# A change to a kernel

A Trainium2 kernel in Tile. Each change is traced through the code before it is run; then its result is given, and at the end why.

## The inputs

From the reference program:

~~~python
D_MODEL = 1024
BATCH = 1
SEQ = 512
DEPTH = 2
N_MIXERS = 2
DN_HEADS = 8
DN_HEAD_DIM = 128
DN_INNER = DN_HEADS * DN_HEAD_DIM
DN_CONV = 4
DN_CHUNK = 64
DN_IN_COLS = 4 * DN_INNER + 2 * DN_HEADS
CV_WIDTH = 31
MEM_LEN = 256
XA_HEADS = 4
XA_HEAD_DIM = D_MODEL // XA_HEADS
D_FF = 4 * D_MODEL
N_DN_LAYERS = (DEPTH + 1) // 2
N_CV_LAYERS = DEPTH // 2
RMS_EPS = 1e-6
LN_EPS = 1e-5
kernel_name = "hybrid_deltanet_conformer_xattn_trunk"
_drawn_inputs = setup_inputs
def setup_inputs(seed: int = 0) -> dict:
    key = jax.random.key(seed)
    ks = jax.random.split(key, 32)
    f32 = jnp.float32
    def nrm(k, shape, scale):
        return jax.random.normal(k, shape, f32) * scale
    def gain(k, shape):
        return 1.0 + 0.02 * jax.random.normal(k, shape, f32)
    dt = jax.random.uniform(ks[6], (N_DN_LAYERS, DN_HEADS), f32, 1e-3, 1e-1)
    return {
        "x": jax.random.normal(ks[0], (BATCH, SEQ, D_MODEL), f32),
        "mem": jax.random.normal(ks[1], (BATCH, MEM_LEN, D_MODEL), f32),
        "dn_norm": gain(ks[2], (N_DN_LAYERS, D_MODEL)),
        "dn_w_in": nrm(ks[3], (N_DN_LAYERS, D_MODEL, DN_IN_COLS), D_MODEL ** -0.5),
        "dn_w_conv": nrm(ks[4], (N_DN_LAYERS, DN_CONV, 3 * DN_INNER), DN_CONV ** -0.5),
        "dn_a_log": jnp.log(jax.random.uniform(ks[5], (N_DN_LAYERS, DN_HEADS), f32, 1.0, 16.0)),
        "dn_dt_bias": dt + jnp.log(-jnp.expm1(-dt)),
        "dn_out_norm": gain(ks[7], (N_DN_LAYERS, DN_HEAD_DIM)),
        "dn_w_out": nrm(ks[8], (N_DN_LAYERS, DN_INNER, D_MODEL), DN_INNER ** -0.5),
        "cv_norm": gain(ks[9], (N_CV_LAYERS, D_MODEL)),
        "cv_w_pw1": nrm(ks[10], (N_CV_LAYERS, D_MODEL, 2 * D_MODEL), D_MODEL ** -0.5),
        "cv_b_pw1": nrm(ks[11], (N_CV_LAYERS, 2 * D_MODEL), 0.02),
        "cv_w_dw": nrm(ks[12], (N_CV_LAYERS, CV_WIDTH, D_MODEL), CV_WIDTH ** -0.5),
        "cv_b_dw": nrm(ks[13], (N_CV_LAYERS, D_MODEL), 0.02),
        "cv_ln_g": gain(ks[14], (N_CV_LAYERS, D_MODEL)),
        "cv_ln_b": nrm(ks[15], (N_CV_LAYERS, D_MODEL), 0.02),
        "cv_w_pw2": nrm(ks[16], (N_CV_LAYERS, D_MODEL, D_MODEL), D_MODEL ** -0.5),
        "cv_b_pw2": nrm(ks[17], (N_CV_LAYERS, D_MODEL), 0.02),
        "xa_norm": gain(ks[18], (DEPTH, D_MODEL)),
        "xa_mem_norm": gain(ks[19], (DEPTH, D_MODEL)),
        "xa_w_q": nrm(ks[20], (DEPTH, D_MODEL, D_MODEL), D_MODEL ** -0.5),
        "xa_w_kv": nrm(ks[21], (DEPTH, D_MODEL, 2 * D_MODEL), D_MODEL ** -0.5),
        "xa_w_o": nrm(ks[22], (DEPTH, D_MODEL, D_MODEL), D_MODEL ** -0.5),
        "mlp_norm": gain(ks[23], (DEPTH, D_MODEL)),
        "mlp_w_up": nrm(ks[24], (DEPTH, D_MODEL, D_FF), D_MODEL ** -0.5),
        "mlp_w_down": nrm(ks[25], (DEPTH, D_FF, D_MODEL), D_FF ** -0.5),
        "final_norm": gain(ks[26], (D_MODEL,)),
    }
def setup_inputs(seed=0):
    import zlib
    import numpy as np
    out = dict(_drawn_inputs(seed))
    spreads = {}
    factors = {'dn_norm': 2.832,
     'dn_out_norm': 4.828,
     'cv_norm': 7.231,
     'cv_b_pw1': 7.209,
     'cv_b_dw': 3.95,
     'cv_ln_g': 6.89,
     'cv_ln_b': 7.95,
     'cv_b_pw2': 4.931,
     'xa_norm': 8.0,
     'xa_mem_norm': 8.0,
     'final_norm': 2.812}
    for name, (base, spread) in spreads.items():
        noise = np.random.default_rng([zlib.crc32(name.encode()), seed]).standard_normal(out[name].shape)
        drawn = base * np.exp(spread * noise) if base else spread * noise
        out[name] = __import__('jax').numpy.asarray(drawn.astype(out[name].dtype))
    for name, factor in factors.items():
        out[name] = (out[name] * factor).astype(out[name].dtype)
    return out
~~~

## The kernel

This version passes the check below. Parts that the changes do not touch are left out, as marked.

~~~python
from contextlib import ExitStack, nullcontext
import concourse.bass as bass
import concourse.tile as tile
from concourse import mybir
from concourse.masks import make_identity
from concourse._compat import with_exitstack
F32 = mybir.dt.float32
F32R = mybir.dt.float32r
AF = mybir.ActivationFunctionType
ALU = mybir.AluOpType
AX = mybir.AxisListType
P = 128
# ... lines 13 to 19 left out
OFF = {n: 8 * i for i, n in enumerate(_VECS)}
# ... lines 21 to 31 left out
def tile_trunk(ctx, tc, xT, memT, x_d, mem_d, prm_d, adt_d, bdw_d, tap_d, fin_d, w_ab, w_kq, w_v, w_z, w_dno, w_pw1, w_pw2,
# ... lines 33 to 45 left out
    def slot(dt=F32, s="u", shape=(P, NT)):
        return up.tile(list(shape), dt, tag="u", name=nm(s))
    def psum(s="ps"):
        return psp.tile([P, NT], F32, tag="ps", name=nm(s))
# ... lines 50 to 66 left out
    def c4(t):
        return t.rearrange("p (c i) -> p c i", c=4)
# ... lines 69 to 157 left out
    for kind, gq in DN_ORDER:
# ... lines 159 to 179 left out
    ws = {"next": 0, "split": 0, "load": 1, "raw": {0: raw0}, "hl": {}}
    def raw_tile(s="raw"):
        return wp.tile([P, 1024], F32, tag="raw", name=nm(s), bufs=RAWB)
    def wload():
        u = ws["load"]
        ws["load"] += 1
# ... lines 186 to 190 left out
        ws["raw"][u] = raw
# ... lines 192 to 194 left out
    def wsplit():
        u = ws["split"]
        ws["split"] += 1
        while ws["load"] <= need[u]:
            wload()
        (kind, i, *j), hf = order[u]
        raw = combos7(i, j[0], hf) if kind == "dn7" else ws["raw"].pop(need[u])
        h = wp.tile([P, 1024], F32R, tag="wh", name=nm("wh"), bufs=NW)
        lo = wp.tile([P, 1024], F32R, tag="wl", name=nm("wl"), bufs=NW)
        first = ws.pop("mg", None) if u != 4 else ws["rb"]
        with tc.issue_after(first.ins) if first else nullcontext():
            ins = [act.copy(h, raw)]
# ... lines 207 to 210 left out
        if not gp:
            ws["ins"] = ins[1]
        if u < 4:
            tc.keep_in_program_order(ins[1])
        ws["hl"][u] = (h, lo)
        if kind == "dn7":
            after7(i, j[0], hf)
    def wnext(key, hf):
        i = ws["next"]
        assert order[i] == (key, hf), (order[i], key, hf)
        while ws["load"] <= need[min(i + NRAW + 1 + 2 * (order[i][0][0] in ("up", "dn7")), len(order) - 1)]:
            wload()
        while ws["split"] < min(i + (NW if i > 2 else (1, 2, 2)[i]), len(order)):
            wsplit()
        ws["next"] += 1
        return ws["hl"].pop(i)
    T7 = {}
    def combos7(layer, g, u):
# ... lines 229 to 231 left out
        t = ws["raw"].pop(need[u + base7[layer, g]])
# ... lines 233 to 241 left out
        pe.matmul(ps, wh, xh, start=first, stop=False)
        pe.matmul(ps, wh, xl, start=False, stop=False)
        pe.matmul(ps, wl, xh, start=False, stop=last)
    def wk(w, k):
        c = slice(k * P, (k + 1) * P)
        return w[0][:, c], w[1][:, c]
    def proj(w, xs, ps, k0=0, k1=KT, inside=None):
# ... lines 249 to 259 left out
    def proj_moving(w, hf, q, xs, pss, cs_=None):
        for c, ps in enumerate(pss):
            if cs_ is not None and c not in cs_:
                continue
            cs = slice(c * P, (c + 1) * P)
            for kk in range(2):
                k = q * 4 + hf * 2 + kk
                xh, xl = xs[k]
                s = slice(kk * 512, (kk + 1) * 512)
# ... lines 269 to 271 left out
    def split(src, s):
        h = slot(F32R, s + "h")
        act.copy(h, src)
# ... lines 275 to 278 left out
    def run(mains, sides):
        last = max(int(k[0]) for k in sides) + 1
        for i in range(max(len(mains), last)):
            low = ws.get("ins")
# ... lines 283 to 294 left out
        def at(self, i, rank, f, *a):
            self.setdefault((i, rank), []).append(lambda: f(*a))
# ... lines 297 to 301 left out
    class Norm:
# ... lines 303 to 307 left out
        def parts(self, t, h, pin=lambda i: i):
            xh = slot(F32R, "xh")
            pin(act.activation(xh, h, AF.Copy, scale=pc(self.g, t)))
# ... lines 311 to 330 left out
        def stat(self):
# ... lines 332 to 335 left out
            act.activation(sd, ps, AF.Sqrt, bias=eps_rms, scale=1.0 / 1024)
            self.rb = slot(s="rb")
            dve.reciprocal(self.rb, sd)
        def stat_tok(self, ss):
            sd = small(4, "sd")
            tc.keep_in_program_order(act.activation(sd, ss, AF.Sqrt, bias=eps_rms, scale=1.0 / 1024))
            self.tok = small(4, "rstd")
            dve.reciprocal(self.tok, sd)
        def spread(self):
# ... lines 345 to 347 left out
            ws["rb"] = act.copy(self.rb, ps2)
            tc.keep_in_program_order(ws["rb"])
# ... lines 350 to 353 left out
    class DeltaNet:
        def __init__(self, norm):
# ... lines 356 to 361 left out
            for s in ("DtM", "KT", "Kt", "Ai", "QT", "BT", "U", "VT", "VB", "Z", "OG", "ps", "M"):
# ... lines 363 to 369 left out
        def gates(self):
# ... lines 371 to 388 left out
            act.activation(e1, abt[:, 0:32], AF.Exp, scale=-1.0)
# ... lines 390 to 415 left out
        def decay_const(self, gq):
            if gq == 0:
# ... lines 418 to 423 left out
                pool.tensor_copy(c4(self.R)[64:128], over_i(ind)[64:128])
            self.L[gq] = slot(F32R, "L")
            pool.tensor_copy(c4(self.L[gq])[0:64], over_i(headm[:, 4 * gq:4 * gq + 4])[0:64])
        def decay_sums(self):
# ... lines 428 to 430 left out
            act.copy(v, ps[:, 0:P])
            for a in (1, 3):
                rs = slice(32 * a, 32 * a + 32)
                tt(dve, v[rs], ps[rs, 0:P], v[rs].bitcast(F32), ALU.subtract)
            urgent.append(tt(dve, c4(self.R)[0:64], over_c(v.bitcast(F32))[0:64], over_i(ind)[0:64], ALU.mult))
        def decay_in(self, gq):
            urgent.append(stt(c4(self.L[gq])[64:128], over_c(self.V.bitcast(F32))[64:128], -1.0,
                over_i(headm[:, 4 * gq:4 * gq + 4])[64:128], ALU.mult, ALU.mult))
        def decay(self, hs):
            if 0 in hs:
# ... lines 441 to 445 left out
            for h in hs:
# ... lines 447 to 449 left out
                act.activation(dt, ps, AF.Relu, scale=-1.0)
                act.activation(dt, dt, AF.Exp, scale=-1.0)
                pool.affine_select(out=c4(dt), in_=c4(dt), pattern=[[0, 4], [1, P]], compare_op=ALU.is_ge, fill=0.0,
# ... lines 453 to 459 left out
        def conv_taps(self, raw, ti, npool):
            w = [pc("w_conv", ti * 4 + j) for j in range(4)]
            a = slot(s="cva")
            act.activation(a, raw[:, 0:512], AF.Copy, scale=w[0])
            for j in range(1, 4):
                if j <= npool:
                    b = slot(s="cvq")
                    act.activation(b, raw[:, j:j + 512], AF.Copy, scale=w[j])
# ... lines 468 to 475 left out
        def ev_k(self, h):
            self.M["k", h] = self.conv_raw(self.ps.pop(("k", h)))
        def tap_k(self, h):
            self.KT[h] = self.conv_taps(self.M.pop(("k", h)), 8 + h, CONV_K)
        def ev_q(self, h):
            self.M["q", h] = self.conv_raw(self.ps.pop(("q", h)))
        def tap_q(self, h):
            self.M["q", h] = self.conv_taps(self.M["q", h], h, CONV_Q)
        def k2(self, h):
            hc = slice(h * 4, h * 4 + 4)
# ... lines 486 to 490 left out
            psg = psum("G")
            for c in range(4):
                cs = slice(c * P, (c + 1) * P)
                pe.matmul(psg[:, cs], kT[:, cs], kT[:, cs], start=True, stop=True)
            sqk = slot(s="sqk")
            act.activation(sqk, ps, AF.Square)
            kt = slot(s="kt")
            act.copy(kt, ps)
            self.Kt[h] = kt
            bt0 = self.BT[h] = slot(s="bt")
            tt(dve, bt0, psg, self.DtM[h], ALU.mult)
            ssk = small(4)
            dve.tensor_reduce(out=ssk, in_=c4(sqk), op=ALU.add, axis=AX.X)
            ts(dve, self.sek[:, hc], ssk, EPS, ALU.add)
            rk = small(4)
            dve.reciprocal(rk, self.sek[:, hc])
            tt(dve, self.s_all[:, hc], rk, self.beta[:, hc], ALU.mult)
            tt(pool, c4(bt0), c4(bt0), over_i(self.s_all[:, hc]), ALU.mult)
        def q2(self, h):
            hc = slice(h * 4, h * 4 + 4)
            kT, qT = self.KT[h], self.M.pop(("q", h))
            ps = psum("ai")
            for c in range(4):
                cs = slice(c * P, (c + 1) * P)
                pe.matmul(ps[:, cs], kT[:, cs], qT[:, cs], start=True, stop=True)
            ai = self.DtM.pop(h)
            tt(dve, ai, ps, ai, ALU.mult)
            self.Ai[h] = ai
            self.QT[h] = qT
        def q3(self, h):
            ps, sq = psum("qt"), slot(s="sqq")
            for c in range(4):
                cs = slice(c * P, (c + 1) * P)
                pe.transpose(ps[:, cs], self.QT[h][:, cs], ident)
            for c in range(4):
                cs = slice(c * P, (c + 1) * P)
                act.activation(sq[:, cs], ps[:, cs], AF.Square, accum_out=self.ssq[:, 4 * h + c:4 * h + c + 1])
        def norm_q(self, gq):
            v = self.ssq[:, 16 * gq:16 * gq + 16]
            ts(dve, v, v, EPS, ALU.add, EPS * P, ALU.mult)
        def fs_in(self, h):
            gq, bt, n = h // 4, c4(self.BT[h]), h % 4 * 4
            if gq not in self.DB:
                self.DB[gq] = fsp.tile([P, 1024], F32, tag="fs", name=nm("DB"))
                pool.memset(self.DB[gq], 0.0)
            db = self.DB[gq].rearrange("p (i n) -> p i n", n=32)
            for b in range(4):
                bs = slice(32 * b, 32 * b + 32)
                (dve.tensor_copy if gq else act.copy)(db[bs, :, n:n + 4], bt[bs, :, bs].rearrange("p c i -> p i c"))
        def fs_begin(self, gq):
            X = fsp.tile([P, 1024], F32, tag="fs", name=nm("X"))
            pool.memset(X, 0.0)
            pool.memset(X[:, 0:1024:33], 1.0)
            FT = fsp.tile([P, 1024], F32, tag="fs", name=nm("FT"))
            dve.transpose(out=FT, in_=self.DB.pop(gq))
            self.fs[gq] = FT, X
        def fs_steps(self, gq, j0, j1):
            B3, X3 = [t.rearrange("p (i j) -> p i j", j=32) for t in self.fs[gq]]
            for j in range(j0, min(j1, 31)):
                n, w = 31 - j, j + 1
                tmp = slot(s="fst")
                t3 = tmp[:, 0:n * w].rearrange("p (i j) -> p i j", j=w)
                tt(dve, t3, B3[:, w:32, j:w].to_broadcast([P, n, w]),
                   X3[:, j:w, 0:w].to_broadcast([P, n, w]), ALU.mult)
                tt(dve, X3[:, w:32, 0:w], X3[:, w:32, 0:w], t3, ALU.subtract)
        def fs_end(self, gq):
            t = fsp.tile([P, 1024], F32, tag="fs", name=nm("UB"))
            dve.transpose(out=t, in_=self.fs[gq][-1])
            self.fs[gq] = t.rearrange("p (i n) -> p n i", n=32)
        def mg_pre(self, h):
            u0 = slot(s="u0")
            pool.memset(u0, 0.0)
            self.M[h] = u0, self.BT.pop(h)
        def mg_a(self, h):
            (u0, bt), n = self.M[h], slice(h % 4 * 4, h % 4 * 4 + 4)
            for b in range(4):
                bs = slice(32 * b, 32 * b + 32)
                (act.copy if b % 2 else dve.tensor_copy)(c4(u0)[bs, :, bs], self.fs[h // 4][bs, n, :])
            x0 = slot(s="x0")
            dve.transpose(out=x0, in_=u0)
            self.M[h] = u0, x0, bt
        def mg_w(self, hs):
            ps = psum("mg").rearrange("p (i c x) -> p i c x", i=4, c=4)
            w = slot(s="w").rearrange("p (i c x) -> p i c x", i=4, c=4)
            for i in range(2):
                for c in range(4):
                    for j in range(2):
                        u0, x0, bt = self.M[hs[2 * j + i]]
                        for r in (32, 96):
                            o = r - 32 * j
                            pe.matmul(ps[o:o + 32, 2 * j + i, c, :], bt[:, c * P + r:c * P + r + 32],
                                      c4(x0)[:, c, r - 32:r], start=True, stop=True)
            for j in range(2):
                ij = slice(2 * j, 2 * j + 2)
                for r in (32, 96):
                    o = r - 32 * j
                    if r == 32:
                        self.w = act.activation(w[r:r + 32, ij], ps[o:o + 32, ij], AF.Copy, scale=-1.0)
                    else:
                        ts(dve, w[r:r + 32, ij], ps[o:o + 32, ij], -1.0, ALU.mult)
# ... lines 591 to 632 stand in the diff
        def tap_v(self, h):
            self.VT[h] = self.conv_taps(self.M.pop(("v", h)), 16 + h, CONV_V[h])
        def norm_k(self, gq):
            hs = slice(16 * gq, 16 * gq + 16)
            tt(dve, self.sdec[:, hs], self.s_all[:, hs], self.egd[:, 32 + 16 * gq:48 + 16 * gq], ALU.mult)
            for a, b in ((self.s_neg, self.s_all), (self.sdec_neg, self.sdec)):
                act.activation(a[:, hs], b[:, hs], AF.Copy, scale=-1.0)
        def root_k(self, gq):
            hs = slice(16 * gq, 16 * gq + 16)
            tc.keep_in_program_order(act.activation(self.nk[:, hs], self.sek[:, hs], AF.Sqrt))
        def v2(self, gq, c, heads=(0, 1, 2, 3)):
            if 0 in heads:
                self.ps["vt", c] = psum("vt")
            ps = self.ps["vt", c]
            for i in heads:
                pe.transpose(ps[:, i * P:(i + 1) * P], self.VT[4 * gq + i][:, c * P:(c + 1) * P], ident)
            if 3 not in heads:
                return
            vb = slot(s="vb")
            tt(dve, c4(vb), c4(ps), over_i(hcv(self.nk, gq, c)), ALU.mult)
            self.VB[gq, c] = vb
        def mm_z(self, gq, u, half):
            q, hf = u // 2, u % 2
            if u == 0 and half == 0:
                self.ps["z"] = [psum("z") for _ in range(4)]
            if half == 0:
                self.M["wz"] = wnext(("z", gq * 2 + q), hf)
            proj_moving(self.M["wz"], hf, q, self.xs, self.ps["z"], (0, 1) if half == 0 else (2, 3))
        def ev_z(self, gq):
            for c in range(4):
                z = slot(s="z")
                act.activation(z, self.ps["z"][c], AF.Silu, scale=self.tok[:, c:c + 1])
                self.Z[gq, c] = z
        def rec(self, gq, c, step):
            cs = slice(c * P, (c + 1) * P)
            hs = [(i, 4 * gq + i, slice(i * P, (i + 1) * P)) for i in range(4)]
            egl = self.egd[:, 0:32]
            M = self.M
            def egt(h):
                return self.egd[:, 64 + 4 * h + c:65 + 4 * h + c]
            if step == 0:
                r = self.VB[gq, c]
                if c > 0:
                    ps = psum("kS")
                    for i, h, isl in hs:
                        pe.matmul(ps[:, isl], self.KT[h][:, cs], self.S[gq][:, isl], start=True, stop=True)
                    r = slot(s="r")
                    for i, h, isl in hs:
                        urgent.append(stt(r[:, isl], ps[:, isl], egt(h), self.VB[gq, c][:, isl], ALU.mult, ALU.subtract))
                    if c < 3:
                        Se = slot(s="Se")
                        for i, h, isl in hs:
                            act.activation(Se[:, isl], self.S[gq][:, isl], AF.Copy, scale=egl[:, 4 * h + c:4 * h + c + 1])
                        M["Se"] = Se
                M["r"] = r
            elif step == 1:
                ps = psum("vn")
                for i, h, isl in hs:
                    pe.matmul(ps[:, isl], self.U[h][:, cs], M["r"][:, isl], start=True, stop=True)
                if c < 3:
                    M["vnd"] = vnd = slot(s="vnd")
                    urgent.append(tt(dve, c4(vnd), c4(ps), over_i(hcv(self.sdec_neg if c else self.sdec, gq, c)), ALU.mult))
                M["vn"] = vn = slot(s="vn")
                for i, h, isl in hs:
                    act.activation(vn[:, isl], ps[:, isl], AF.Copy,
                                   scale=(self.s_neg if c else self.s_all)[:, 4 * h + c:4 * h + c + 1])
            else:
                S0 = self.S[gq]
                if c < 3:
                    ps = psum("S")
                    for i, h, isl in hs:
                        pe.matmul(ps[:, isl], self.Kt[h][:, cs], M["vnd"][:, isl], start=True, stop=True)
                    S1 = slot(s="S")
                    if c == 0:
                        act.copy(S1, ps)
                    else:
                        urgent.append(tt(dve, S1, M["Se"], ps, ALU.add))
                    self.S[gq] = S1
                o = None
                if c > 0:
                    ps = psum("qS")
                    for i, h, isl in hs:
                        pe.matmul(ps[:, isl], self.QT[h][:, cs], S0[:, isl], start=True, stop=True)
                    o = slot(s="oq")
                    for i, h, isl in hs:
                        act.activation(o[:, isl], ps[:, isl], AF.Copy, scale=egt(h))
                pso = psum("o")
                for i, h, isl in hs:
                    pe.matmul(pso[:, isl], self.Ai[h][:, cs], M["vn"][:, isl], start=True, stop=True)
                M["o", gq, c] = pso, o
        def o_gate(self, gq, c):
            pso, o = self.M.pop(("o", gq, c))
# ... lines 725 to 727 left out
            if c == 0:
                self.M["ms", gq] = small(16)
            sq = slot(s="osq")
            for i in range(4):
                isl = slice(i * P, (i + 1) * P)
                act.activation(sq[:, isl], pso[:, isl], AF.Square, accum_out=self.M["ms", gq][:, 4 * c + i:4 * c + i + 1])
# ... lines 734 to 736 left out
        def o_norm(self, gq):
            me = small(16)
            stt(me.rearrange("p (c h) -> p c h", h=4), self.M.pop(("ms", gq)).rearrange("p (c h) -> p c h", h=4), 1.0 / P,
# ... lines 740 to 744 left out
            for c in range(4):
                og = c4(self.OG[gq, c])
                tt(dve if c > 2 - gq else pool, og, og, over_i(rc[:, 4 * c:4 * c + 4]), ALU.mult)
        def head_out(self, h):
            ps = psum("ogT")
            for c in range(4):
                cs = slice(c * P, (c + 1) * P)
                pe.transpose(ps[:, cs], self.OG[h // 4, c][:, (h % 4) * P:(h % 4 + 1) * P], ident)
            oh = slot(F32R, "oh")
            act.activation(oh, ps, AF.Copy, scale=pc("out_norm"))
# ... lines 755 to 773 left out
    def mem_stat():
        ss, sd = mem.pop("ss"), small(2, "msd")
        tt(dve, ss[:, 0:2], ss[:, 0:2], ss[:, 2:4], ALU.add)
        act.activation(sd, ss[:, 0:2], AF.Sqrt, bias=eps_rms, scale=1.0 / 1024)
        mem["tok"] = keepc(2, "mtok")
        dve.reciprocal(mem["tok"], sd)
    def mem_spread():
        ps = psum("mrs")
        spread_t(ps, mem["tok"], 2)
        mem["rs"] = slot(s="mrs")
        act.copy(mem["rs"][:, 0:256], ps[:, 0:256])
    def mem_gain(layer, half):
# ... lines 786 to 788 left out
        for j in (2 * half, 2 * half + 1):
# ... lines 790 to 794 left out
            for i in range(2):
                ks = slice(i * 256, (i + 1) * 256)
                src = mem["m"][j][:, ks]
                g = pc(gn, 2 * j + i)
                act.activation(mh[:, ks], src, AF.Copy, scale=g)
# ... lines 800 to 802 left out
    def kv_unit(layer, u):
# ... lines 804 to 806 left out
        if u < 8:
# ... lines 808 to 814 left out
            if hf == 1 and layer == 1:
                kh, kl = slot(F32R, "Kh"), slot(F32R, "Kl")
                act.copy(kh, mem["ps"])
# ... lines 818 to 839 left out
    def v_ev(layer, g):
        V = KV[layer][1]
        for mt in range(2):
            r, ps = mem["tok"][:, mt:mt + 1], mem["ps"][mt]
            vh, vl = slot(F32R, "Vh"), slot(F32R, "Vl")
            if layer == 1:
                act.copy(vh, ps)
                tt(dve, vl, ps, vh.bitcast(F32), ALU.subtract)
            else:
                act.activation(vh, ps, AF.Copy, scale=r)
# ... lines 850 to 855 left out
    def xattn(layer, norm, hres, nxt):
# ... lines 857 to 866 left out
        def sc(h):
            pr = []
            kh, kl = K[h]
            for tp in range(2):
                ps = psum("sc")
                mxn = small(2)
                for i in range(2):
                    t = tp * 2 + i
                    t_ = slice(t * P, (t + 1) * P)
                    o = ps[:, i * 256:(i + 1) * 256]
                    for d in range(2):
                        ks = slice(d * 256, (d + 1) * 256)
# ... lines 879 to 891 left out
                p3 = pe_.rearrange("p (t m) -> p t m", t=2)
                tt(pool, p3, p3, over_i(rs, 256), ALU.mult)
# ... lines 894 to 906 left out
        def pv(h):
            for d in range(2):
                ps = psum("pv")
                for mt in range(2):
                    vh, vl = V[mt, h // 2]
                    vs = slice((h % 2) * 256 + d * P, (h % 2) * 256 + (d + 1) * P)
# ... lines 913 to 940 left out
        w1, p1 = ow(1)
        proj(w1, outs, p1, 0, 6)
# ... lines 943 to 945 left out
        for k in (6, 7):
            proj(w0, outs, p0, k, k + 1)
            proj(w1, outs, p1, k, k + 1)
# ... lines 949 to 955 left out
    def mlp7(layer, norm, hres, nxt=None, mid=None):
# ... lines 957 to 963 left out
        def turn(i):
# ... lines 965 to 968 left out
            act.copy(a, ps)
# ... lines 970 to 978 left out
        def early(o, u0):
            tt(dve, u0[:, 256:512], u0[:, 256:512], u0[:, 0:256], ALU.subtract)
            o["11"], o["R3"] = pair(split(u0, "a"))
        def late(o, u0, u1):
            x, y, r = slot(s="s12"), slot(s="s4"), slot(F32R, "s4")
            tt(dve, x[:, 256:512], u1[:, 256:512], u0[:, 256:512], ALU.subtract)
            tt(dve, x[:, 0:256], u0[:, 0:256], x[:, 256:512], ALU.subtract)
# ... lines 986 to 988 left out
            act.copy(r[:, 0:256], y[:, 0:256])
            tt(dve, r[:, 256:512], y[:, 0:256], r[:, 0:256].bitcast(F32), ALU.subtract)
            o["S4"] = [r[:, 0:256], r[:, 256:512]]
        def dn7(g, ops):
            bank = {}
            def part(left, w, ps, c, h, opens, c0=0, c1=512):
                for kk in range(2):
                    k, s = 2 * h + kk, slice(kk * 512 + c0, kk * 512 + c1)
# ... lines 997 to 1000 left out
            def product(i):
# ... lines 1002 to 1007 left out
                if layer == 1 and (g, i) == (3, 6):
                    ws_.append(wnext(("dn7", layer, g), 13))
                    for h in range(2):
                        part(left, ws_[h], bank[key][0], 0, h, opens)
# ... lines 1012 to 1014 left out
                for c, h in todo:
                    if h == len(ws_):
                        ws_.append(wnext(("dn7", layer, g), 2 * i + 1))
                    part(left, ws_[h], bank[key][c], c, h, opens)
                    if h == 1:
                        evict(right, c, bank[key][c])
            def last_tile(left, ws_):
                cut, xs_ = (0, 320, 512), []
                for e in range(2):
                    c0, c1 = cut[e], cut[e + 1]
                    ps, x = psum("dn")[:, 0:c1 - c0], slot(s="fx")[:, 0:c1 - c0]
                    for h in range(2):
                        part(left, ws_[h], ps, 1, h, h == 0, c0, c1)
# ... lines 1028 to 1030 left out
            def into(key, c, ps, op=ALU.add):
                k = key + (c,)
                if k not in acc:
                    acc[k] = acc_tile(key)
                    act.activation(acc[k], ps, AF.Copy, scale=1.0 if op == ALU.add else -1.0)
# ... lines 1036 to 1064 left out
        def outs(tiles):
# ... lines 1066 to 1070 left out
            for k, i in enumerate(tiles):
# ... lines 1072 to 1081 left out
        def final(n, m, c):
            opens = n not in fin or fin[n][4][c] is None
            x = acc[n, m, c]
            gs = slice(512 - m * 512, 1024 - m * 512)
# ... lines 1086 to 1094 left out
            act.activation(sd[:, c:c + 1], s1[:, c:c + 1], AF.Sqrt, bias=s0[:, c:c + 1], scale=1.0 / 1024)
# ... lines 1096 to 1098 left out
            r = slice(cs[0], cs[-1] + 1)
            dve.reciprocal(rc[:, r], sd[:, r])
            for c in cs:
                y1, gs1 = ys[c]
                y = slot(s="y")
                rows = slice(n * 256 + c * P, n * 256 + c * P + P)
                act.activation(y1, y1, AF.Copy, scale=rc[:, c:c + 1])
                stt(y, acc[n, m, c], rc[:, c:c + 1], gt[0][:, gs], ALU.mult, ALU.mult)
                nc.sync.dma_start(out=yT[rows, gs1], in_=y1)
                nc.sync.dma_start(out=yT[rows, gs], in_=y)
        def close(xs_):
# ... lines 1110 to 1116 left out
            act.activation(sd[:, 1:2], s1[:, 1:2], AF.Sqrt, bias=s0[:, 1:2], scale=1.0 / 1024)
            dve.reciprocal(rc[:, 1:2], sd[:, 1:2])
            for x, c0, c1 in xs_:
                y, gs = slot(s="y")[:, 0:c1 - c0], slice(512 + c0, 512 + c1)
                stt(y, x, rc[:, 1:2], gt[0][:, gs], ALU.mult, ALU.mult)
                nc.sync.dma_start(out=yT[384:512, gs], in_=y)
            act.activation(y1, y1, AF.Copy, scale=rc[:, 1:2])
# ... lines 1124 to 1158 left out
    def conformer(norm, hres, nxt, rest):
# ... lines 1160 to 1175 left out
        def pw_ev(m):
# ... lines 1177 to 1181 left out
            if m == 0:
                x4 = c4(wp.tile([P, 544], F32, tag="cv", name=nm("xp"), bufs=NCV))
                pool.memset(x4[:, :, 0:8], 0.0)
                stt(x4[:, :, 8:136], c4(a), pc("b_pw1", m), c4(sg), ALU.add, ALU.mult)
                todo_p.extend(pool_conv(m, x4))
                return
            if m < NTAP:
                x7 = fsp.tile([P, 1024], F32, tag="fs", name=nm("x7"))[:, 0:1008].rearrange("p (q t) -> p q t", q=7)
                pool.memset(x7[:, :, 0:10], 0.0)
                stt(x7[:, 3:7, 8:136], c4(a), pc("b_pw1", m), c4(sg), ALU.add, ALU.mult)
                act.copy(x7[:, 0:3, 9:137], x7[:, 4:7, 8:136])
# ... lines 1193 to 1195 left out
            x4 = c4(x)
# ... lines 1197 to 1211 left out
        def pool_conv(m, x4):
            a = acc[m] = slot(s="ca")
            def tap(d):
                w, u, e = pc("w_tap", m * 31 + 30 - d), d // 4, d % 4
                if d == 0:
                    act.activation(c4(a), x4[:, :, 8:136], AF.Identity, scale=w, bias=pc("b_dw", m))
                    return
                b = slot(s="cvp")
                act.activation(c4(b)[:, e:4], x4[:, 0:4 - e, 8 - u:136 - u], AF.Copy, scale=w)
                if e:
                    act.activation(c4(b)[:, 0:e], x4[:, 4 - e:4, 7 - u:135 - u], AF.Copy, scale=w)
                tt(pool, a, a, b, ALU.add)
            return [lambda d=d: tap(d) for d in range(31)]
        def dve_conv(m, x7):
            def tap(d):
                w, u, e = pc("w_tap", m * 31 + 30 - d), d // 4, d % 4
                src = x7[:, 3 - e:7 - e, 8 - u:136 - u]
                if d == 0:
                    st["ca"] = psum("ca")
                    act.activation(c4(st["ca"]), src, AF.Identity, scale=w, bias=pc("b_dw", m))
                    return
                a = c4(st["ca"])
                first["tap"] = dve.scalar_tensor_tensor(out=a, in0=src, scalar=w, in1=a, op0=ALU.mult, op1=ALU.add)
                if d == 30:
                    acc[m] = slot(s="ca")
                    act.copy(acc[m], st.pop("ca"))
# ... lines 1238 to 1241 left out
            def tap_p(d):
                w, u, e = pc("w_tap", m * 31 + 30 - d), d // 4, d % 4
                y = b if d == n else slot(s="cvp")
                act.activation(c4(y), x7[:, 3 - e:7 - e, 8 - u:136 - u], AF.Copy, scale=w)
# ... lines 1246 to 1248 left out
            def join():
# ... lines 1250 to 1252 left out
                act.copy(acc[m], st.pop("ca"))
# ... lines 1254 to 1267 left out
        def turn(m):
# ... lines 1269 to 1272 left out
            for r in range(4):
                y = ps[:, r * P:(r + 1) * P]
                act.copy(Y[r][m // 4][:, m % 4 * P:m % 4 * P + P], y)
# ... lines 1276 to 1311 left out
        def ln_out(m):
# ... lines 1313 to 1316 left out
            act.activation(a, ps, AF.Silu, scale=pc("ln_g", m), bias=pc("ln_b", m))
# ... lines 1318 to 1324 left out
        after = {}
# ... lines 1326 to 1328 left out
        for i, (kind, u) in enumerate(CONV_SEQ):
# ... lines 1330 to 1350 left out
            gate = [x for x in (ws["ins"], mem.get("kf")) if x is not None] if i >= 15 else []
# ... lines 1352 to 1365 left out
    ws["split"], ws["hl"][0] = 1, hl0
    ws["raw"].pop(0)
    pin = tc.keep_in_program_order
    for i in range(4):
        s = slice(i * 256, (i + 1) * 256)
        pin(act.copy(hl0[0][:, s], raw0[:, s]))
        pin(tt(dve, hl0[1][:, s], raw0[:, s], hl0[0][:, s].bitcast(F32), ALU.subtract))
        for k in (2 * i, 2 * i + 1):
            n0.parts(k, xin[k], pin)
            if k == 0:
                wab3 = wab.rearrange("p (k x) -> p k x", k=KT)
                pin(act.copy(ab3[:, :, 0:16], wab3))
# ... lines 1378 to 1393 left out
            wsplit()
            root_table()
        pin(act.activation(xtok[c], xtok[c], AF.Square, accum_out=ss0[:, c:c + 1]))
    n0.stat_tok(ss0)
    D = DeltaNet(n0)
    mains, S = [], Sides()
    at = {}
    def main(kind, h):
        at[kind, h] = len(mains)
        k2 = (kind, h) == ("k", 2)
        mains.extend(halves((kind, h // 2), h % 2, n0.xs, D.ps, (kind, h), 3 if k2 else 4, {CUT_G: D.gates} if k2 else None))
    def mm_ab():
        w = wnext(("k", 0), 0)
        D.ps["ab"], D.ps["k", 0] = psum("ab"), psum("h")
        for k in range(KT):
            (xh, xl), (wh, wl), ps = n0.xs[k], wk(w, k), D.ps["k", 0]
            ab = D.ps["ab"]
            pe.matmul(ps, wh, xh, start=k == 0, stop=False)
            pe.matmul(ps, wl, xh, start=False, stop=False)
            if k:
                pe.matmul(ab[0:32, :], abp[:, 32 * k:32 * k + 32], xh, start=False, stop=False)
            pe.matmul(ps, wh, xl, start=False, stop=k == KT - 1)
            if k == 0:
                pe.matmul(ab[0:32, :], abp[:, 0:32], xh, start=True, stop=False)
            pe.matmul(ab[0:16, :], abp[:, 32 * k:32 * k + 16], xl, start=False, stop=k == KT - 1)
    mains.extend([mm_ab, lambda: None, lambda: None, lambda: None])
    at["k", 0] = 2
    for kind, gq in DN_ORDER:
        at[kind, "g", gq] = len(mains)
        if kind == "z":
            for u in range(4):
                for half in range(2):
                    mains.append(lambda gq=gq, u=u, half=half: D.mm_z(gq, u, half))
        else:
            for h in range(4 * gq, 4 * gq + 4):
                if (kind, h) != ("k", 0):
                    main(kind, h)
    at["kv"] = len(mains)
    for u in range(16):
        mains.append(lambda u=u: kv_unit(0, u))
    S.at(T_STAT + 1, 0, n0.spread)
    S.at(T_STAT + 1, 0, D.gates_in)
    for h in range(8):
        uk = max(at["k", h] + 1, T_STAT + 1)
        uq, uv = at["q", h] + 1, at["v", h] + 1
        for u, ev, t, tap, d, key, lag in ((uk, D.ev_k, TAPK.get(h, uk), D.tap_k, D.KT, h, LAG[0]),
                                           (uq, D.ev_q, TAPQ.get(h, uq), D.tap_q, D.M, ("q", h), LAG[1]),
                                           (uv, D.ev_v, TAPV[h], D.tap_v, D.VT, h, LAG[2])):
            S.at(u, 4, ev, h)
            rank = 4 if t == u else 5
            S.at(t, rank, tap, h)
            if (t, rank) == (T_DEC - 1, 5):
                S.at(T_DEC, 3, D.silu, d, key, True)
            else:
                S.at(t + lag, rank + 0.1, D.silu, d, key)
    for gq in range(2):
        S.at(at["z", "g", gq] + 7, 4, D.ev_z, gq)
    S.at(T_STAT + 2, 1, D.decay_const, 0)
    S.at(T_DEC - 1, 2, D.decay_sums)
    S.at(T_DEC - 1, 3, D.decay_in, 0)
    S.at(T_DEC, 2, D.decay, [0, 1, 2, 3])
    S.at(DEC1[0] - 2, 5, D.decay_const, 1)
    S.at(DEC1[0], 5, D.decay_in, 1)
    for i, hh in enumerate(([4, 5], [6, 7])):
        S.at(DEC1[i] + 2, 2, D.decay, hh)
    for h in range(8):
        S.at(K2[h], 2, D.k2, h)
        S.at(K2[h] + 2, 5, D.fs_in, h)
        S.at(Q2[h], 2, D.q2, h)
        S.at(Q3[h], 3, D.q3, h)
    for gq in range(2):
        f0, nf = FS[gq]
        S.at(f0, 5, D.fs_begin, gq)
        for i in range(nf):
            S.at(f0 + i, 6, D.fs_steps, gq, i * 31 // nf, (i + 1) * 31 // nf)
        S.at(f0 + nf, 1, D.fs_end, gq)
        for h in range(4 * gq, 4 * gq + 4):
            S.at(f0 + nf, 1, D.mg_a, h)
        S.at(f0 + 1, 7, D.norm_k, gq)
        S.at(f0 + nf + 2, 7, D.norm_q, gq)
# ... lines 1474 to 1484 stand in the diff
            S.at(u + 1, 0, D.v2, gq, c, (3,))
        n = 0
        for c in range(4):
            for step in range(3):
                S.at(REC[gq] + n, 0, D.rec, gq, c, step)
                n += 1
            S.at(REC[gq] + n + (c < 3 if gq == 1 else -(c == 1)), 5, D.o_gate, gq, c)
        S.at(ONORM[gq], 1, D.o_norm, gq)
    S.at(MSQ - 4, 7, mem_tok)
    for j in range(4):
        S.at(MSQ + j, 7, mem_square, j)
    S.at(MSQ + 6, 3, mem_stat)
    for gq in range(2):
        S.at(ROOT_K[gq], 7, D.root_k, gq)
    S.at(MEM, 7, mem_load)
    S.at(MEM + 4, 3, mem_spread)
    S.at(at["kv"] - MGAIN, 6, mem_gain, 0, 0)
    S.at(at["kv"] - MGAIN + 1, 6, mem_gain, 0, 1)
    os_, xres, wdo = [], [], {}
    def do_mm(q, m):
        if m % 2 == 0:
            wdo[0] = wnext(("do", 2 * q + m // 4), m // 2 % 2)
        ps = psum("do")
        for k in range(4):
            mm3(ps, wk(wdo[0], m % 2 * 4 + k), os_[4 * q + k], k == 0, k == 3)
        return ps
    def do_first(m):
        ps = do_mm(0, m)
        tt(dve, xres[m], ps, xres[m], ALU.add)
    S.at(at["kv"] + 4, 2, k_late)
    S.at(len(mains), 8, v_ev, 0, 1)
    at["do"] = len(mains)
    for m in range(8):
        mains.append(lambda m=m: do_first(m))
    for i in range(4):
        S.at(HO + i, 6, lambda i=i: os_.append(D.head_out(i)))
    S.at(at["do"] - 4, 8, lambda: xres.extend(load_x()))
    run(mains, S)
    h = []
    n1 = Norm("xa_norm0")
    def do_ev(m, ps):
        hn = slot(s="h")
        tt(dve, hn, ps, xres[m], ALU.add)
        h.append(hn)
        n1.add(m, hn)
    for i in range(4, 8):
        os_.append(D.head_out(i))
    for m in range(8):
        do_ev(m, do_mm(1, m))
    n2 = Norm("mlp_norm0")
    h = xattn(0, n1, h, n2)
    n3 = Norm("cv_norm")
    h, rest = mlp7(0, n2, h, n3, lambda: (mem_gain(1, 0), mem_gain(1, 1), taps(NTAP)))
    n4 = Norm("xa_norm1")
    h = conformer(n3, h, n4, rest)
    n5 = Norm("mlp_norm1")
    h = xattn(1, n4, h, n5)
    mlp7(1, n5, h)
NSLOT = 69
NCV = 6
NRAW = 3
RAWB = 6
BLOCKS7 = ["12", "22", "11", "21"]
PARTS7 = {"T3": ["12", "22"], "T1": ["12", "11"], "T2": ["22", "12", "11"]}
DONE7 = {"21": (0, 0), "22": (0, 1), "T1": (1, 1), "T4": (1, 0)}
ACC_CV = (("p",), (1, 0), (0, 0))
ORDER7 = [("11", "11", "a", True), ("R3", "T3", "b", True), ("S1", "T1", "c", True), ("12", "21", "a", False),
          ("R2", "T2", "b", False), ("S4", "22", "c", False), ("22", "T4", "e", True)]
LAST7 = [[ORDER7[_i] for _i in _o] for _o in ((0, 1, 2, 4, 5, 3, 6), (1, 0, 4, 2, 3, 5, 6))]
DN_ORDER = (("k", 0), ("q", 0), ("z", 0), ("v", 0), ("k", 1), ("q", 1), ("z", 1), ("v", 1))
LAG = (0, 0, 1)
WARM = 9
FENCE = 9
T_STAT = 5
CUT_G = 5
T_DEC = 13
NW = 3
CONV_K, CONV_Q, CONV_V = 0, 1, (1, 1, 0, 0, 1, 1, 0, 0)
DEC1 = (39, 45)
ROOT_K = (32, 72)
K2 = (16, 15, 18, 19, 45, 46, 49, 48)
# ... lines 1566 to 1572 stand in the diff
HO = 77
REC = (44, 75)
MEM = 50
MSQ = 26
TAPK = {2: 12, 3: 12}
TAPQ = {0: 12}
TAPV = (37, 38, 39, 40, 69, 69, 70, 71)
STAT = 2
TAPS_U = (6,) * 16 + (3, 2, 1, 2, 2, 2, 2, 2, 3) + (0,) * 7
TAPS_C = {5: 9, 6: 7, 7: 5}
SHARE = 8
CONV_SEQ = [("p", i) for i in range(16)] + [("k", i) for i in range(16)]
CONV_AFTER = [(3, ("t", 6)), (11, ("d", 1)), (14, ("c", 5, 0, 1, 2, 3)), (14, ("t", 7)), (16, ("c", 6, 0, 1, 2, 3)),
              (16, ("d", 2)), (18, ("c", 7, 0, 1, 2, 3)), (19, ("d", 0)), (23, ("d", 3)), (26, ("s", 0)), (27, ("d", 4)), (27, ("l", 0))]
CONV_AFTER += [(24, ("m", 3)), (25, ("m", 0)), (26, ("m", 1)), (27, ("m", 2))]
CONV_AFTER.sort(key=lambda a: (a[0], "ctdsml".find(a[1][0])))
CONV_AFTER += [(_i, ("o", _m)) for _m, _i in enumerate((29, 29, 30, 30, 30, 31, 31, 31))]
def _tiles_a(np, w):
    k, c = w.shape
    return w.reshape(k // 128, 128, c // 128, 128).transpose(2, 1, 0, 3)
def _pack_a(np, w, order=None):
    t = _tiles_a(np, w)
    if order is not None:
        t = t[order]
    m = t.shape[0]
    return np.ascontiguousarray(t.reshape(m // 2, 2, 128, 1024).transpose(0, 2, 1, 3).reshape(m // 2, 128, 2048))
def _pack_b(np, w):
    c = w.shape[1]
    t = w.reshape(2, 4, 128, c // 512, 512).transpose(3, 0, 2, 1, 4)
    return np.ascontiguousarray(t.reshape(c // 512 * 2, 128, 2048))
def _taps(np, w):
    wt = w.T.reshape(8, 4, 32, 31)
    e = np.zeros((4, 32, 8, 4, 9, 4), w.dtype)
    for s in range(4):
        for u in range(9):
            for r in range(4):
                d = r - s + 4 * u
                if 0 <= d <= 30:
                    e[s, :, :, :, u, r] = wt[:, :, :, 30 - d].transpose(2, 0, 1)
    e = e.reshape(128, 8, 4, 9, 4)
    e = np.concatenate([e[:, :, :, 0:8].reshape(128, 8, 128), e[:, :, :, 8].reshape(128, 8, 16)], axis=2)
    e = e.reshape(4, 32, 8, 9, 16)[:, :, NTAP:]
    t = np.zeros((8 - NTAP, 9, 4, 32, 16, 32), w.dtype)
    for c in range(32):
        t[:, :, :, c, :, c] = e[:, c].transpose(1, 2, 0, 3)
    return t.reshape(8 - NTAP, 9, 128, 512)
def _layout(np, i):
    i = {k: np.asarray(v) for k, v in i.items()}
    f = np.ascontiguousarray
    def vec(v):
        return v.reshape(-1, 128).T
    r = {}
    r["xT"] = f(i["x"][0].T)
    r["memT"] = f(i["mem"][0].T.reshape(4, 2, 128, 256).transpose(0, 2, 1, 3).reshape(4, 128, 512))
    r["x"] = f(i["x"][0])
    r["mem"] = f(i["mem"][0])
    vecs = [i["dn_norm"][0], i["cv_norm"][0], i["xa_norm"][0], i["xa_norm"][1], i["xa_mem_norm"][0],
            i["xa_mem_norm"][1], i["mlp_norm"][0], i["mlp_norm"][1], i["cv_ln_g"][0],
            i["cv_ln_b"][0], i["cv_b_pw2"][0], i["cv_b_dw"][0], i["cv_b_pw1"][0]]
    cols = [vec(v) for v in vecs]
    cols.append(i["dn_w_conv"][0].T.reshape(24, 128, 4).transpose(1, 0, 2).reshape(128, 96))
    cols.append(i["cv_w_dw"][0].T.reshape(8, 128, 31)[:NTAP].transpose(1, 0, 2).reshape(128, NTAP * 31))
    cols.append(i["dn_out_norm"][0].reshape(128, 1))
    r["prm"] = f(np.concatenate(cols, axis=1))
    r["adt"] = f(np.concatenate([i["dn_a_log"][0], i["dn_dt_bias"][0]]))
    r["bdw"] = f(i["cv_b_dw"][0])
    r["tap"] = f(_taps(np, i["cv_w_dw"][0]))
    r["fin"] = f(i["final_norm"])
    w = i["dn_w_in"][0]
    r["w_ab"] = f(w[:, 4096:].reshape(8, 128, 16).transpose(1, 0, 2).reshape(128, 128))
    r["w_kq"] = _pack_a(np, w[:, :2048], [8, 9, 10, 11, 0, 1, 2, 3, 12, 13, 14, 15, 4, 5, 6, 7])
    r["w_v"] = _pack_a(np, w[:, 2048:3072])
    r["w_z"] = _pack_b(np, w[:, 3072:4096])
    r["w_dno"] = f(_tiles_a(np, i["dn_w_out"][0]).reshape(2, 2, 2, 128, 2, 4, 128).transpose(4, 0, 3, 1, 2, 5, 6)
                   .reshape(4, 128, 2048))
    r["w_pw1"] = _pack_a(np, i["cv_w_pw1"][0], [m for h in range(8) for m in (h, 8 + h)])
    r["w_pw2"] = _pack_a(np, i["cv_w_pw2"][0])
    r["w_q"] = np.stack([_pack_a(np, i["xa_w_q"][j]) for j in range(2)])
    r["w_k"] = np.stack([_pack_a(np, i["xa_w_kv"][j][:, :1024]) for j in range(2)])
    r["w_vv"] = np.stack([_pack_b(np, i["xa_w_kv"][j][:, 1024:]) for j in range(2)])
# ... lines 1653 to 1671 left out
~~~

## The check

Each version is built for the chip and then run in the instruction-level simulator with its race detector on. The run must end, and the outputs must be finite and agree with the reference within bounds. A version can fail by a data race, a semaphore race, a deadlock, NaN or inf, wrong values, a read of memory that it has not written, or a refusal by the build. The simulator fills memory that was never written with NaN and refuses most reads of bytes that still belong to an earlier tile. Tile gives a tile its slot at its first write; tiles of one tag take their slots in the order in which the code first writes them, while other ready work may be reordered; a deadlock over slots is found when the kernel is built.

## Change 1, to the kernel above

~~~diff
--- before.py
+++ after.py
@@ -591,42 +591,53 @@
             for i, h in enumerate(hs):
                 self.M[h] = *self.M[h], w[:, i]
         def mg_y(self, hs):
+            ps = psum("mg")[:, 0:3 * P].rearrange("p (i c x) -> p i c x", i=3, c=4)
+            for i in range(3):
+                for c in range(4):
+                    for part, j, h in ((1, 1, hs[i]), (0, 0, hs[i]), (2, 2, hs[i]), (3, i, hs[3])):
+                        u0, x0, bt, w = self.M[h]
+                        k = slice(96, 128) if j == 2 else slice(32, 64)
+                        wc, d = w[k, c, :], c4(u0)[k, c, k]
+                        pe.matmul(ps[32 * part:32 * part + 32, i, c, :], *((d, wc) if j == 1 else (wc, d)),
+                                  start=True, stop=True)
+            for j in (1, 0, 2):
+                for i, h in enumerate(hs):
+                    part, i = (3, j) if i == 3 else (j, i)
+                    u0, x0, bt, w = self.M[h]
+                    o = (c4(u0)[0:32, :, 32:64], c4(x0)[32:64, :, 0:32], c4(u0)[64:96, :, 96:128])[j]
+                    p = ps[32 * part:32 * part + 32, i]
+                    if j == 2 or j == 0 and h % 2:
+                        dve.tensor_copy(o, p)
+                    else:
+                        ws["mg"] = act.copy(o, p)
             for h in hs:
-                u0, x0, bt, w = self.M[h]
-                ps = psum("mg")
-                p3 = ps[:, 0:P].rearrange("p (c x) -> p c x", c=4)
+                self.M[h] = self.M[h][:3]
+        def mg_half(self, hs, r0, operands, out):
+            ps = psum("mg").rearrange("p (j c x) -> p j c x", j=2, c=4)
+            rows = slice(r0, r0 + 64), slice(64 - r0, 128 - r0)
+            for j in range(2):
                 for c in range(4):
-                    w1, w3, d1, d3 = w[32:64, c, :], w[96:128, c, :], c4(u0)[32:64, c, 32:64], c4(u0)[96:128, c, 96:128]
-                    for r, l, m in ((32, d1, w1), (0, w1, d1), (64, w3, d3)):
-                        pe.matmul(p3[r:r + 32, c, :], l, m, start=True, stop=True)
-                act.copy(c4(x0)[32:64, :, 0:32], p3[32:64])
-                dve.tensor_copy(c4(u0)[64:96, :, 96:128], p3[64:96])
-                act.copy(c4(u0)[0:32, :, 32:64], p3[0:32])
-                self.M[h] = u0, x0, bt
-        def mg_half(self, hs, r0, operands, out):
-            ps = [psum("mg") for h in hs]
-            rows = [slice(abs(r0 - 64 * i), abs(r0 - 64 * i) + 64) for i in range(2)]
-            for c in range(4):
-                for h, p, r in zip(hs, ps, rows):
-                    pe.matmul(p[r, 64 * c:64 * c + 64], *operands(h, c), start=True, stop=True)
-            for h, p, r in zip(hs, ps, rows):
-                out(h, p[r, 0:256])
+                    for i in range(2):
+                        pe.matmul(ps[rows[i], j, c, :], *operands(hs[2 * j + i], c), start=True, stop=True)
+            for j in range(2):
+                for i in range(2):
+                    out(hs[2 * j + i], ps[rows[i], j])
         def mg_t(self, hs):
             def operands(h, c):
                 u0, x0, bt = self.M[h]
                 return bt[:, c * P + 64:c * P + P], c4(x0)[:, c, 0:64]
             def out(h, p):
-                t = slot(s="w")
-                ws["mg"] = act.activation(t[64:128, 0:256], p, AF.Copy, scale=-1.0)
+                t = slot(s="w")[:, 0:256].rearrange("p (c x) -> p c x", c=4)
+                ws["mg"] = act.activation(t[64:128], p, AF.Copy, scale=-1.0)
                 self.M[h] = self.M[h][0], t
             self.mg_half(hs, 64, operands, out)
         def mg_end(self, hs):
             def operands(h, c):
                 u0, t = self.M[h]
-                return t[64:128, 64 * c:64 * c + 64], c4(u0)[64:128, c, 64:128]
+                return t[64:128, c, :], c4(u0)[64:128, c, 64:128]
             def out(h, p):
                 u0 = self.U[h] = self.M.pop(h)[0]
-                dve.tensor_copy(c4(u0)[0:64, :, 64:128], p.rearrange("p (c x) -> p c x", c=4))
+                dve.tensor_copy(c4(u0)[0:64, :, 64:128], p)
             self.mg_half(hs, 0, operands, out)
         def ev_v(self, h):
             self.M["v", h] = self.conv_raw(self.ps.pop(("v", h)))
@@ -1474,11 +1485,8 @@
         for i in range(4):
             h = 4 * gq + i
             S.at(f0 + nf - 4 + i, 5, D.mg_pre, h)
-            if i == 3:
-                S.at(MG[gq], 1, D.mg_w, range(h - 3, h + 1))
-            for j, f in enumerate((D.mg_y, D.mg_t, D.mg_end)):
-                if i % 2:
-                    S.at(MG[gq] + 1 + j + i // 2, 1, f, (h - 1, h))
+        for j, f in enumerate((D.mg_w, D.mg_y, D.mg_t, D.mg_end)):
+            S.at(MG[gq] + j, 1, f, range(4 * gq, 4 * gq + 4))
         for c in range(4):
             u = at["v", 4 * gq + 3] + V2[gq]
             S.at(u, 3, D.v2, gq, c, (0, 1, 2))
@@ -1566,7 +1574,7 @@
 Q2 = (18, 20, 22, 23, 48, 50, 50, 53)
 Q3 = (24, 25, 27, 29, 55, 56, 57, 59)
 FS = ((22, 9), (52, 8))
-MG = (36, 68)
+MG = (37, 69)
 V2 = (10, 9)
 MGAIN = 12
 ONORM = (74, 88)
~~~

### Trace

1. The hunks, in order.
- `mg_y`: four heads at once; one "ps" PSUM tile cut to `[:, 0:384]`, viewed (i=3, c=4, x=32); 48 matmuls into four quadrants; 12 copies into `u0`/`x0`; `ws["mg"]` is now also set here; `self.M[h]` is cut to three entries.
- `mg_half`: one PSUM tile viewed (j=2, c=4, x=64) for four heads, instead of one tile per head.
- `mg_t`: `t` is a view (c=4, x=64); write of `t[64:128]`.
- `mg_end`: operand `t[64:128, c, :]`; `p` already 3-D.
- Schedule: `mg_w`, `mg_y`, `mg_t`, `mg_end` at `MG[gq]+0..3`, each with four heads.
- `MG` (36, 68) becomes (37, 69).

2. What `mg_y` reads. After `mg_w`, `self.M[h] = u0, x0, bt, w[:, i]`, with `w[:, i]` of shape [128, 4, 32]. `mg_w` writes `w[r:r+32, ij]` for r = 32, 96 and both `ij`, so `w[32:64]` and `w[96:128]` are written for all four heads. `u0` is memset in `mg_pre` and its diagonal blocks are filled in `mg_a`. Every operand has a writer.

3. Products in `mg_y`, against the old code. Old: rows 32 took (d1, w1) into `x0[32:64,:,0:32]`; rows 0 took (w1, d1) into `u0[0:32,:,32:64]`; rows 64 took (w3, d3) into `u0[64:96,:,96:128]`. New: j=1 gives k=32:64 and (d, wc); j=0 gives k=32:64 and (wc, d); j=2 gives k=96:128 and (wc, d). The output tuple indexed by j matches the old destinations. Head `hs[3]` has part 3, j=i, slot i. In the copy loop, `part, i = (3, j) if i == 3` reads `ps[96:128, j]`, the same place. Head 1 with j=2 reads `ps[64:96, 1]`, written by tuple (2, 2, hs[1]). The values agree, and all 4 × 3 × 4 regions are written once.

4. Written-bits. All matmuls have `start=True, stop=True` and nothing accumulates. A start clears bits and leaves data, so each region keeps its product until it is copied.

5. Row tiles in the `mg_y` bank. Both operands start at partition `k.start`, so the row tile is 32 for j=0,1 and 96 for j=2; K=32. The column tile is 32·part. The issue order (row, quadrant) is:
- i=0, c=0: (32, Q1), (32, Q0), (96, Q2), (32, Q3); it repeats for c=1..3.
- i=1: the same, since part 3 has j=1, row 32.
- i=2: (32, Q1), (32, Q0), (96, Q2), (96, Q3).

Q0 and Q1 only ever get row 32, and Q2 only row 96, as in the old code. Q3 gets row 32 for i=0,1 and row 96 for i=2. So two row tiles of one tiling mode write one bank × quadrant. The old code never did that: it had three quadrants, each with one row tile.

6. Can those two writes overlap? The Trainium skill, page "PSUM — Partial Sum Buffer", states that different row tiles cannot access one bank at once, that software must synchronise them, and that two such writes into one bank × quadrant raise the collision error from 4 fp32 columns per matmul; these write 32. The last row-32 write to Q3 is (i=1, c=3, part 3), columns 224:256. The first row-96 write is (i=2, c=0, part 3), columns 256:288. Between them stand three matmuls: (32,Q1), (32,Q0), (96,Q2).

7. Does queue order separate them? The Trainium skill, page "TensorE: Matmul & The Clock Gate", states that matmuls start and end in program order, but that different row groups run concurrently with starts a few ns apart. Order of completion therefore does not mean that the earlier write has finished before the later begins. The two intervening row-32 matmuls use other column groups, so they need not wait for the Q3 write either. The columns are disjoint and no read of `ps` is written between the matmuls, so no data dependency places a semaphore there; Tile gives two TensorE instructions queue order only. No printed line closes this. It is a bank conflict with nothing ordering it, first reached at side step 38 for gq=0.

8. Was the tuple order a guard? Three matmuls space the pair, but spacing is no wait. The suspicion stays open.

9. Copies of `mg_y`. ScalarE and VectorE both read one bank; Tile serialises same-bank pairs of two engines within a tensor, and TensorE writes against both. Partition shifts appear for head 3: `ps[96:128]` to `x0[32:64]`, `u0[0:32]`, `u0[64:96]`, each 32 partitions starting at a quadrant boundary, one input from PSUM, fp32 output to SBUF. Each operand takes its partitions from its own dim 0, so these are legal; `mg_w` shifts `o` to `r` likewise. The copies write off-diagonal blocks of `u0`, disjoint from the diagonal blocks read, and come after all matmuls.

10. `mg_half` rows. r0=64: `rows` = 64:128, 0:64. r0=0: 0:64, 64:128. The old `abs(r0 - 64*i)` gives the same pairs. x = 512/8 = 64; four regions (i, j) of [64, 4, 64] fill the bank, one per head `hs[2j+i]`, and `out` reads `ps[rows[i], j]` for the same head.

11. Row tiles in `mg_half`. In `mg_t` the operands `bt[:, ...]` and `c4(x0)[:, c, 0:64]` have K=128, a single row tile. In `mg_end` both operands start at partition 64 with K=64 for every head. One row tile per bank in each, so sharing the bank is sound here.

12. `mg_t`/`mg_end` shapes. `t[64:128]` is [64, 4, 64] as `p`. `t[64:128, c, :]` equals old columns 64c:64c+64, all written by the activation. `c4(u0)[0:64,:,64:128]` is [64, 4, 64]. `mg_t` unpacks three entries, which `[:3]` supplies. Four of `mg_t`'s `w` slots are live together instead of two, in tag "u" with `NSLOT = 69`; the live total cannot be formed from the printed lines, so a slot deadlock is not excluded. PSUM use falls from 12 tiles to 3 per group.

13. Schedule. gq=0: `mg_pre` 27..30, `mg_a` 31, `mg_w` 37, `mg_y` 38, `mg_t` 39, `mg_end` 40. The old last `mg_end` was 36+1+2+1 = 40. `rec` step 1 reads `self.U` at 45. gq=1: `mg_a` 60, then 69..72, first `U` read at 76. All writers precede readers. `ws["mg"]` is used only for `issue_after`, pointing to an instruction traced earlier, so it forms no cycle; it still ends as the last `mg_t` activation unless popped earlier. The body of `run` is left out.

14. Weighing. Values, indices and first writes hold in steps 2-4 and 10-13. A slot deadlock is possible but not shown. The one fault in the printed lines is step 5-7: quadrant 3 of the `mg_y` bank is written from row tile 32 and then from row tile 96 without a wait. The doubt is whether Tile adds a wait or the detector treats the intervening row-96 and row-32 matmuls as separation. The forecast is a PSUM bank conflict reported as a race.

Verdict before the run: it fails with a data race (chance of passing: 45 in 100).

### Result

The version failed with a data race.

~~~text
PsumBankConflict: PSUM bank conflict (core 0): PE WRITE(mg_276_1407) and the earlier PE WRITE(mg_276_1407) both use PSUM bank 0, partitions 96-127, and nothing orders them: the earlier instruction is PE instruction #614 and engine PE is only synchronized with PE instructions through #569. PSUM collision: two Tensor Engine matmuls from different row tiles (stationary operands at SBUF partitions 32 and 96, tiling mode 32x32) write the same PSUM bank quadrant (partitions 96-127 and 96-127) without ordering. The PE array runs different row tiles of one tiling mode concurrently; on trn2 this is NRT error 1004 (PSUM_COLLISION) at 4 or more fp32 columns per matmul and silently wrong sums at 1-2 columns.
Prior Instruction I-1439 :  PE Matmult out=[dt.float32@mg_276_1407_set+49376:[[512, 32], [1, 32]]] in=[dt.float32@w_266_1333_set+16864:[[512, 32], [1, 32]], dt.float32@u0_238_1165_set+16800:[[512, 32], [1, 32]]] start_tensor_calc=True stop_tensor_calc=True tile_size=(32, 32) tile_position=(32, 96) 
Current Instruction I-1443 :  PE Matmult out=[dt.float32@mg_276_1407_set+49408:[[512, 32], [1, 32]]] in=[dt.float32@u0_238_1165_set+49248:[[512, 32], [1, 32]], dt.float32@w_266_1333_set+49536:[[512, 32], [1, 32]]] start_tensor_calc=True stop_tensor_calc=True tile_size=(32, 32) tile_position=(96, 96) 
~~~

## Trying a fix

Steps 5 to 7 found it. The earlier write, I-1439, PE instruction #614 (PE is synchronized only through #569), starts at partition 96, column 224, from row 32; I-1443 starts at column 256, from row 96. Both use partitions 96-127, head `hs[3]`'s part 3.

~~~diff
--- before.py
+++ after.py
@@ -592,19 +592,18 @@
                 self.M[h] = *self.M[h], w[:, i]
         def mg_y(self, hs):
-            ps = psum("mg")[:, 0:3 * P].rearrange("p (i c x) -> p i c x", i=3, c=4)
-            for i in range(3):
+            ps = psum("mg").rearrange("p (i c x) -> p i c x", i=4, c=4)
+            for i in range(4):
                 for c in range(4):
-                    for part, j, h in ((1, 1, hs[i]), (0, 0, hs[i]), (2, 2, hs[i]), (3, i, hs[3])):
-                        u0, x0, bt, w = self.M[h]
+                    for j in (1, 0, 2):
+                        u0, x0, bt, w = self.M[hs[i]]
                         k = slice(96, 128) if j == 2 else slice(32, 64)
                         wc, d = w[k, c, :], c4(u0)[k, c, k]
-                        pe.matmul(ps[32 * part:32 * part + 32, i, c, :], *((d, wc) if j == 1 else (wc, d)),
+                        pe.matmul(ps[32 * j:32 * j + 32, i, c, :], *((d, wc) if j == 1 else (wc, d)),
                                   start=True, stop=True)
             for j in (1, 0, 2):
                 for i, h in enumerate(hs):
-                    part, i = (3, j) if i == 3 else (j, i)
                     u0, x0, bt, w = self.M[h]
                     o = (c4(u0)[0:32, :, 32:64], c4(x0)[32:64, :, 0:32], c4(u0)[64:96, :, 96:128])[j]
-                    p = ps[32 * part:32 * part + 32, i]
+                    p = ps[32 * j:32 * j + 32, i]
                     if j == 2 or j == 0 and h % 2:
                         dve.tensor_copy(o, p)
~~~

All four heads now use quadrant `j` and slot `i`: quadrants 0 and 1 see only row tile 32, quadrant 2 only row tile 96, as before the change. Four slots of 128 columns fill the same 512-column bank, and 48 matmuls and 12 copies remain, so no tile is added. The build got past its slot check. The remaining risk is a fault later in the run, in `mg_t`, `mg_end` or the moved schedule; their operands and regions were recounted without finding one. Chance of passing: 90 in 100.

The patched version passed the check.

The run confirms that one row tile per quadrant clears the reported pair and that the moved schedule, `mg_t` and `mg_end` pass; the patched version was not run on a chip. The patch cures the fault and adds no wait. It gives up the use of quadrant 3 in the `mg_y` bank, and keeps four heads in one PSUM tile. No other printed place needs mending.

## Why change 1 failed

The rule, from the message and the Trainium skill ("PSUM — Partial Sum Buffer"): matmuls from different row tiles of one tiling mode must not write one bank × quadrant without a wait or an explicit drain.

Before the change, `mg_y` also mixed rows 32 and 96 in one bank, but each quadrant had one row tile; that protected it, and the patch restores it. The vendor guide quoted on that page says that different row tiles cannot access one whole bank at the same time; the message and the page's measurement go by quadrant. The patched `mg_y`, like the old one, still has rows 32 and 96 in one bank, on different quadrants.

The kernel could fail on a chip if the two writes overlap: the page gives error 1004 from 4 fp32 columns, and these write 32 (not run on a chip, and three matmuls lie between).

The trace in hindsight. Steps 5 to 7 decided it, and step 6 named the reported pair. The result settles step 14's doubt: Tile added no wait, and the intervening matmuls did not count as separation. It also settles step 12's slot deadlock, since the kernel built and ran; the patched version keeps the four live slots. The message does not name the group, so "side step 38 for gq=0" is likely, and it rests on the partly left-out body of `run`. Step 13's "used only for `issue_after`" covers printed lines only.

To carry over. When small-K matmuls are packed into one PSUM tile, list for each output quadrant the start partition of the operands over all loop trips. Two different row tiles of one tiling mode on one quadrant of one bank with no wait or explicit drain between them are a bank conflict, even on disjoint columns.
